# A change to a kernel

A Trainium2 kernel in Tile. Each change is traced through the code before it is run; then its result is given, and at the end why.

## The reference

~~~python
import jax, jax.numpy as jnp
from jax import lax
import numpy as np
D_MODEL = 1024
BATCH = 1
SEQ = 1024
DEPTH = 2
FOX_HEADS = 8
FOX_HEAD_DIM = 64
FOX_WIDTH = FOX_HEADS * FOX_HEAD_DIM
RET_HEADS = 4
RET_HEAD_DIM = 128
RET_WIDTH = RET_HEADS * RET_HEAD_DIM
MIX_WIDTH = FOX_WIDTH + RET_WIDTH
IN_COLS = 3 * FOX_WIDTH + FOX_HEADS + 4 * RET_WIDTH
D_FF = 4 * D_MODEL
Q_BLOCK = 128
RET_CHUNK = 128
ROPE_BASE = 10000.0
LN_EPS = 1e-5
GN_EPS = 1e-5
DEEPNORM_ALPHA = (2 * DEPTH) ** 0.25
DEEPNORM_BETA = (8 * DEPTH) ** -0.25
kernel_name = "fox_retention_hybrid_deepnorm"
SPLITS = [FOX_WIDTH, 2 * FOX_WIDTH, 3 * FOX_WIDTH, 3 * FOX_WIDTH + FOX_HEADS,
          3 * FOX_WIDTH + FOX_HEADS + RET_WIDTH, 3 * FOX_WIDTH + FOX_HEADS + 2 * RET_WIDTH,
          3 * FOX_WIDTH + FOX_HEADS + 3 * RET_WIDTH]
def layernorm(x, g, b):
    xf = x.astype(jnp.float32)
    mu = jnp.mean(xf, axis=-1, keepdims=True)
    var = jnp.mean(jnp.square(xf - mu), axis=-1, keepdims=True)
    y = (xf - mu) * lax.rsqrt(var + LN_EPS)
    return (y * g + b).astype(x.dtype)
def rotary(x):
    s, d = x.shape[1], x.shape[-1]
    half = d // 2
    inv_freq = ROPE_BASE ** (-jnp.arange(half, dtype=jnp.float32) / half)
    ang = jnp.arange(s, dtype=jnp.float32)[:, None] * inv_freq[None, :]
    cos = jnp.cos(ang)[None, :, None, :]
    sin = jnp.sin(ang)[None, :, None, :]
    x1, x2 = x[..., :half].astype(jnp.float32), x[..., half:].astype(jnp.float32)
    return jnp.concatenate([x1 * cos - x2 * sin, x1 * sin + x2 * cos], axis=-1).astype(x.dtype)
def fox_attention(q, k, v, log_f):
    b, s, h, d = q.shape
    n_blocks = s // Q_BLOCK
    scale = d ** -0.5
    c = jnp.cumsum(log_f.astype(jnp.float32), axis=1).transpose(0, 2, 1)
    qb = q.reshape(b, n_blocks, Q_BLOCK, h, d).transpose(1, 0, 2, 3, 4)
    cb = c.reshape(b, h, n_blocks, Q_BLOCK).transpose(2, 0, 1, 3)
    key_pos = jnp.arange(s)
    def block(args):
        i, q_i, c_i = args
        scores = jnp.einsum('bqhd,bkhd->bhqk', q_i, k).astype(jnp.float32) * scale
        bias = c_i[..., :, None] - c[..., None, :]
        q_pos = i * Q_BLOCK + jnp.arange(Q_BLOCK)
        causal = key_pos[None, :] <= q_pos[:, None]
        logits = jnp.where(causal, scores + bias, -jnp.inf)
        p = jax.nn.softmax(logits, axis=-1)
        return jnp.einsum('bhqk,bkhd->bqhd', p.astype(v.dtype), v)
    out = lax.map(block, (jnp.arange(n_blocks), qb, cb))
    return out.transpose(1, 0, 2, 3, 4).reshape(b, s, h * d)
def retention_chunkwise(q, k, v, gamma):
    b, s, h, dk = q.shape
    dv = v.shape[-1]
    n_chunks = s // RET_CHUNK
    log_g = jnp.log(gamma)
    idx = jnp.arange(RET_CHUNK, dtype=jnp.float32)
    diff = idx[:, None] - idx[None, :]
    decay_mask = jnp.where(diff >= 0,
                           jnp.exp(log_g[:, None, None] * jnp.maximum(diff, 0.0)), 0.0)
    xi = jnp.exp(log_g[:, None] * (idx + 1.0))[..., None]
    zeta = jnp.exp(log_g[:, None] * (RET_CHUNK - 1.0 - idx))[..., None]
    chunk_decay = jnp.exp(log_g * RET_CHUNK)[:, None, None]
    def to_chunks(t):
        return t.reshape(b, n_chunks, RET_CHUNK, h, t.shape[-1]).transpose(1, 0, 3, 2, 4)
    def step(state, inp):
        q_i, k_i, v_i = inp
        inner = jnp.einsum('bhqd,bhkd->bhqk', q_i, k_i) * decay_mask
        o = (jnp.einsum('bhqk,bhkv->bhqv', inner, v_i)
             + jnp.einsum('bhqd,bhdv->bhqv', q_i * xi, state))
        state = chunk_decay * state + jnp.einsum('bhkd,bhkv->bhdv', k_i * zeta, v_i)
        return state, o
    state0 = jnp.zeros((b, h, dk, dv), jnp.float32)
    _, out = lax.scan(step, state0, (to_chunks(q), to_chunks(k), to_chunks(v)))
    return out.transpose(1, 0, 3, 2, 4).reshape(b, s, h, dv)
def head_groupnorm(x, g):
    xf = x.astype(jnp.float32)
    mu = jnp.mean(xf, axis=-1, keepdims=True)
    var = jnp.mean(jnp.square(xf - mu), axis=-1, keepdims=True)
    return ((xf - mu) * lax.rsqrt(var + GN_EPS) * g).astype(x.dtype)
def hybrid_layer(x, w_in, w_out, w_ff1, w_ff2, ln1_g, ln1_b, ln2_g, ln2_b, b_forget, ret_gn_g, gamma):
    b, s, _ = x.shape
    proj = jnp.einsum('bsd,dc->bsc', x, w_in)
    fq, fk, fv, f_logit, rq, rk, rv, rg = jnp.split(proj, SPLITS, axis=-1)
    fshape = (b, s, FOX_HEADS, FOX_HEAD_DIM)
    log_f = jax.nn.log_sigmoid((f_logit + b_forget).astype(jnp.float32))
    fox_out = fox_attention(fq.reshape(fshape), fk.reshape(fshape), fv.reshape(fshape), log_f)
    rshape = (b, s, RET_HEADS, RET_HEAD_DIM)
    q_r = rotary(rq.reshape(rshape))
    k_r = rotary(rk.reshape(rshape)) * (RET_HEAD_DIM ** -0.5)
    ret = retention_chunkwise(q_r, k_r, rv.reshape(rshape), gamma)
    ret = head_groupnorm(ret, ret_gn_g).reshape(b, s, RET_WIDTH).astype(x.dtype)
    ret_out = jax.nn.silu(rg) * ret
    mixed = jnp.concatenate([fox_out.astype(x.dtype), ret_out], axis=-1)
    mix = jnp.einsum('bsc,cd->bsd', mixed, w_out)
    x = layernorm(DEEPNORM_ALPHA * x + mix, ln1_g, ln1_b)
    hid = jnp.square(jax.nn.relu(jnp.einsum('bsd,df->bsf', x, w_ff1)))
    ff = jnp.einsum('bsf,fd->bsd', hid, w_ff2)
    return layernorm(DEEPNORM_ALPHA * x + ff, ln2_g, ln2_b)
def setup_inputs(seed: int = 0) -> dict:
    key = jax.random.key(seed)
    ks = jax.random.split(key, 12)
    f32 = jnp.float32
    x = jax.random.normal(ks[0], (BATCH, SEQ, D_MODEL), f32)
    w_in = jax.random.normal(ks[1], (DEPTH, D_MODEL, IN_COLS), f32) * D_MODEL ** -0.5
    col = jnp.arange(IN_COLS)
    is_value = (((col >= SPLITS[1]) & (col < SPLITS[2]))
                | ((col >= SPLITS[5]) & (col < SPLITS[6])))
    w_in = w_in * jnp.where(is_value, DEEPNORM_BETA, 1.0).astype(f32)
    w_out = jax.random.normal(ks[2], (DEPTH, MIX_WIDTH, D_MODEL), f32) * (MIX_WIDTH ** -0.5 * DEEPNORM_BETA)
    w_ff1 = jax.random.normal(ks[3], (DEPTH, D_MODEL, D_FF), f32) * (D_MODEL ** -0.5 * DEEPNORM_BETA)
    w_ff2 = jax.random.normal(ks[4], (DEPTH, D_FF, D_MODEL), f32) * (D_FF ** -0.5 * DEEPNORM_BETA)
    ln1_g = 1.0 + 0.02 * jax.random.normal(ks[5], (DEPTH, D_MODEL), f32)
    ln1_b = 0.02 * jax.random.normal(ks[6], (DEPTH, D_MODEL), f32)
    ln2_g = 1.0 + 0.02 * jax.random.normal(ks[7], (DEPTH, D_MODEL), f32)
    ln2_b = 0.02 * jax.random.normal(ks[8], (DEPTH, D_MODEL), f32)
    b_forget = jax.random.uniform(ks[9], (DEPTH, FOX_HEADS), f32, 1.0, 5.0)
    ret_gn_g = 1.0 + 0.02 * jax.random.normal(ks[10], (DEPTH, RET_HEADS, RET_HEAD_DIM), f32)
    return {"x": x, "w_in": w_in, "w_out": w_out, "w_ff1": w_ff1, "w_ff2": w_ff2,
            "ln1_g": ln1_g, "ln1_b": ln1_b, "ln2_g": ln2_g, "ln2_b": ln2_b,
            "b_forget": b_forget, "ret_gn_g": ret_gn_g}
def reference(x, w_in, w_out, w_ff1, w_ff2, ln1_g, ln1_b, ln2_g, ln2_b, b_forget, ret_gn_g):
    gamma = 1.0 - jnp.exp2(-5.0 - jnp.arange(RET_HEADS, dtype=jnp.float32))
    for layer in range(DEPTH):
        x = hybrid_layer(x, w_in[layer], w_out[layer], w_ff1[layer], w_ff2[layer],
                         ln1_g[layer], ln1_b[layer], ln2_g[layer], ln2_b[layer],
                         b_forget[layer], ret_gn_g[layer], gamma)
    return x
_drawn_inputs = setup_inputs
def setup_inputs(seed=0):
    import zlib
    import numpy as np
    out = dict(_drawn_inputs(seed))
    spreads = {}
    factors = {'ret_gn_g': 8.0}
    for name, (base, spread) in spreads.items():
        noise = np.random.default_rng([zlib.crc32(name.encode()), seed]).standard_normal(out[name].shape)
        drawn = base * np.exp(spread * noise) if base else spread * noise
        out[name] = __import__('jax').numpy.asarray(drawn.astype(out[name].dtype))
    for name, factor in factors.items():
        out[name] = (out[name] * factor).astype(out[name].dtype)
    return out
~~~

## The kernel

This version passes the check below. Parts that the changes do not touch are left out, as marked.

~~~python
from contextlib import ExitStack
import numpy as np
import concourse.bass as bass
import concourse.tile as tile
from concourse import mybir
from concourse._compat import with_exitstack
F32 = mybir.dt.float32
F32R = mybir.dt.float32r
BF16 = mybir.dt.bfloat16
AF = mybir.ActivationFunctionType
ALU = mybir.AluOpType
PSUM = bass.MemoryType.PSUM
DRAM = bass.MemoryType.DRAM
P = 128
S = 1024
D = 1024
L = 2
FH, FD = 8, 64
RH, RD = 4, 128
NT = S // P
C_FQ, C_FK, C_FV = 0, 512, 1024
C_RQ, C_RK, C_RV, C_RG = 1544, 2056, 2568, 3080
ALPHA = (2 * L) ** 0.25
EPS = 1e-5
# ... lines 25 to 34 stand in the diff
    ang = np.arange(S, dtype=np.float32)[:, None] * inv.astype(np.float32)[None, :]
    rope = np.stack([np.cos(ang), np.sin(ang)], axis=1).astype(np.float32)
    eye = np.eye(P, dtype=np.float32)
    j, i = np.meshgrid(np.arange(P), np.arange(P), indexing="ij")
    keep = (j <= i).astype(np.float32)
# ... lines 40 to 49 left out
def hybrid_trunk(ctx: ExitStack, tc, x, w_in, w_out, w_ff1, w_ff2, ln1_g, ln1_b, ln2_g, ln2_b,
                 b_forget, ret_gn_g, cst_d, rope_d, out):
    nc = tc.nc
    A, V, G, PE, SP = nc.scalar, nc.vector, nc.gpsimd, nc.tensor, nc.sync
    cp = ctx.enter_context(tc.tile_pool(name="cp", bufs=1))
    act = ctx.enter_context(tc.tile_pool(name="act", bufs=ACT_SLOTS))
    wp = ctx.enter_context(tc.tile_pool(name="wp", bufs=RING))
    dp = ctx.enter_context(tc.tile_pool(name="dp", bufs=1, space=DRAM))
    ps_mm = ctx.enter_context(tc.tile_pool(name="psmm", bufs=2, space=PSUM))
    ps_qk = ctx.enter_context(tc.tile_pool(name="psqk", bufs=2, space=PSUM))
    ps_tr = ctx.enter_context(tc.tile_pool(name="pstr", bufs=2, space=PSUM))
    ps_pv = ctx.enter_context(tc.tile_pool(name="pspv", bufs=2, space=PSUM))
    cst = cp.tile([P, 576], F32, tag="cst", name="cst")
    SP.dma_start(cst, cst_d)
    ident = cst[:, 0:128]
    keep2 = cst[:, 128:384]
    gq = cst[:, 512:544]
    gk = cst[:, 544:576]
    ibf = cp.tile([P, P], BF16, tag="ibf", name="ibf")
    V.tensor_copy(ibf, ident)
    mbf = cp.tile([P, P], BF16, tag="mbf", name="mbf")
# ... lines 71 to 77 stand in the diff
    v_d = dp.tile([S, FH, 2, FD], F32R, tag="v_d", name="v_d")
    c_d = dp.tile([FH, S], F32, tag="c_d", name="c_d")
    r_d = dp.tile([S, RH * RD], F32, tag="r_d", name="r_d")
    x_d = dp.tile([S, D], F32, tag="x_d", name="x_d")
    uid = [0]
    def nm(s):
        uid[0] += 1
        return f"{s}_{uid[0]}"
    rot = [0]
    def bank():
        rot[0] += 1
# ... lines 89 to 94 stand in the diff
            V.tensor_tensor(lo, src, hi.bitcast(F32), op=ALU.subtract)
        else:
            A.mul(hi, src, scale)
            V.scalar_tensor_tensor(lo, src, scale, hi.bitcast(F32), op0=ALU.mult, op1=ALU.subtract)
    specs, order = {}, []
    def spec(key, ap):
        specs[key] = ap
        order.append(key)
    for l in range(L):
        wi = w_in[l].rearrange("(k p) c -> p k c", p=P)
        wo = w_out[l].rearrange("(k p) c -> p k c", p=P)
        w1 = w_ff1[l].rearrange("(k p) c -> p k c", p=P)
# ... lines 107 to 111 left out
        for r in range(2):
            for name, c0 in (("rq", C_RQ), ("rk", C_RK), ("rg", C_RG), ("rv", C_RV)):
                block((name, r), c0 + 256 * r, 256)
        for p in range(FH // 2):
            for name, c0 in (("fq", C_FQ), ("fk", C_FK)):
                spec((l, name, p), wi[:, :, c0 + 128 * p : c0 + 128 * p + 128])
# ... lines 118 to 130 stand in the diff
        key = order[emitted[0]]
        emitted[0] += 1
        src = specs[key]
        _, kk, cc = src.shape
        st = wp.tile([P, kk, cc], F32, tag="wst", name=nm("wst"), bufs=2)
        SP.dma_start(st, src)
        hi = wp.tile([P, kk, cc], F32R, tag="whi", name=nm("whi"))
        lo = wp.tile([P, kk, cc], F32R, tag="wlo", name=nm("wlo"))
        split(hi, lo, st)
        loaded[key] = (hi, lo)
    def weight(*key):
        while emitted[0] < min(len(order), place[key] + 1 + AHEAD):
            load_next()
        return loaded.pop(key)
    def mm3(ps, lhs, rhs, ks, first=True, last=True):
        n = len(ks)
        for i, k in enumerate(ks):
            for j, (a, b) in enumerate(((1, 0), (0, 1), (0, 0))):
                PE.matmul(ps, lhs(a, k), rhs(b, k), start=first and i == 0 and j == 0,
                          stop=last and i == n - 1 and j == 2)
# ... lines 151 to 154 left out
        def tile(self, part, g, h):
            key = (part, g, h)
            if key not in self.t:
                self.t[key] = self.pool.tile([P, 4, 512], F32R, tag=self.tag, name=nm(self.tag))
            return self.t[key]
        def at(self, part, k, t0, n):
            t = self.t[(part, k // 4, t0 // 512)]
            return t[:, k % 4, t0 % 512 : t0 % 512 + n]
    def transpose_in(dst, src, tt, groups=2):
        for g in range(groups):
            tr = ps_tr.tile([P, 4, P], F32, tag="tr", name=nm("tr"))
            for j in range(4):
                PE.transpose(tr[:, j, :], src[:, (4 * g + j) * P : (4 * g + j + 1) * P], ident)
            o = (tt % 4) * P
            split(dst.tile(0, g, tt // 4)[:, :, o : o + P], dst.tile(1, g, tt // 4)[:, :, o : o + P], tr)
    def rstd_of(pool, mv, n):
        sd = pool.tile([P, n], F32, tag="sd", name=nm("sd"), bufs=2)
        G.tensor_scalar(sd, mv[:, :, 1], EPS, 1.0, op0=ALU.add, op1=ALU.mult)
        rs = pool.tile([P, n], F32, tag="rs", name=nm("rs"), bufs=2)
        G.tensor_tensor(rs, sd, half[:, 0:n], op=ALU.pow)
# ... lines 175 to 205 stand in the diff
        z = pool.tile([P, NT, FH], F32, tag="z", name=nm("z"), bufs=1)
        for tt in range(NT):
            ps = bank()
            mm3(ps[:, 0:264], lambda a, k: xT.at(a, k, tt * P, P), lambda b, k: wv[k // 4][b][:, k % 4, :], range(8))
            store(ps[:, 0:256], tt, 1, 4)
            V.tensor_tensor(z[:, tt, :], ps[:, 256:264], bf, op=ALU.add)
        return z
    def forget_sums(z, pool):
# ... lines 214 to 217 left out
        na, e, u, d, ru, ln, sp = (t(s) for s in ("f_na", "f_e", "f_u", "f_d", "f_ru", "f_ln", "f_sp"))
        V.scalar_tensor_tensor(na, zf, -1.0, zf, op0=ALU.mult, op1=ALU.min)
        A.activation(e, na, AF.Exp)
        V.tensor_scalar(u, e, 1.0, None, op0=ALU.add)
        V.scalar_tensor_tensor(d, u, -1.0, e, op0=ALU.add, op1=ALU.subtract)
        V.reciprocal(ru, u)
        A.activation(ln, u, AF.Ln)
        V.tensor_tensor(d, d, ru, op=ALU.mult)
# ... lines 226 to 239 stand in the diff
            for tp in range(NT // 2):
                ps = bank()
                for j in range(2):
# ... lines 243 to 250 stand in the diff
                rb = pool.tile([P, 2, 2, 2, 64], F32, tag="rb", name=nm("rb"), bufs=2)
                for j in range(2):
                    tt = 2 * tp + j
                    for h in range(2):
                        sc = gt[:, tt * RH + 2 * r + h : tt * RH + 2 * r + h + 1]
                        for o, tab in ((ra, cos), (rb, sin)):
                            V.scalar_tensor_tensor(o[:, j, h], p4[:, j, h], sc,
                                                   tab[:, tt, :].unsqueeze(1).broadcast_to([P, 2, 64]),
                                                   op0=ALU.mult, op1=ALU.mult)
                nat = pool.tile([P, 2, 2, 2, 64], F32, tag="n" + name, name=nm("n" + name), bufs=4 if natural is not None else 2)
                for j in range(2):
                    G.tensor_tensor(nat[:, j, :, 0, :], ra[:, j, :, 0, :], rb[:, j, :, 1, :], op=ALU.subtract)
# ... lines 263 to 275 stand in the diff
        kT = rotate("rk", gk, kn)
        gates = []
        for tp, ps in project("rg"):
            gt = pool.tile([P, 2, 256], F32, tag="gt", name=nm("gt"), bufs=4)
            A.activation(gt.rearrange("p a b -> p (a b)"), ps, AF.Silu)
# ... lines 281 to 327 stand in the diff
                ps = ps_mm.tile([P, 512], F32, tag="mm", name=nm("mm"))
# ... lines 329 to 339 stand in the diff
            t = pool.tile([P, RH * RD], F32, tag="rl", name=nm("rl"), bufs=1)
# ... lines 341 to 350 stand in the diff
            for part in range(2):
                kt = pool.tile([P, S], F32R, tag=f"ks{part}", name=nm("ks"), bufs=2)
# ... lines 353 to 421 stand in the diff
            cos = pool.tile([P, NT, 64], F32, tag="cos", name=nm("cos"))
# ... lines 423 to 467 stand in the diff
            if c < 4:
                return mix[c][:, part, t0 : t0 + n]
            return mr.at(part, c - 4, t0, n)
        with tc.tile_pool(name=f"p3_{l}", bufs=1) as pool:
            acc = []
            for tp in range(NT // 2):
                if tp == 0:
                    a = pool.tile([P, 2, D], F32, tag="acc", name=nm("acc"))
# ... lines 476 to 480 left out
            lg = pool.tile([P, D], F32, tag="lg", name=nm("lg"))
            lb = pool.tile([P, D], F32, tag="lb", name=nm("lb"))
# ... lines 483 to 488 left out
                        x1T.t[(part, g, hf)] = pool.tile([P, 4, 512], F32R, tag="x1T", name=nm("x1T"), bufs=8)
            stats = pool.tile([P, NT, 2, 6], F32, tag="stats", name=nm("stats"))
            for dq in range(4):
                w = {g: weight(l, "wo", dq, g) for g in (1, 0)}
                for tp in range(NT // 2):
# ... lines 494 to 497 left out
                    zz = acc[tp][:, :, 256 * dq : 256 * dq + 256]
                    V.scalar_tensor_tensor(zz, zz, ALPHA, ps.rearrange("p (j n) -> p j n", j=2), op0=ALU.mult, op1=ALU.add)
                    if dq % 2 == 1:
                        for j in range(2):
                            V.bn_stats(stats[:, 2 * tp + j, dq // 2, :], acc[tp][:, j, 512 * (dq // 2) : 512 * (dq // 2) + 512])
# ... lines 503 to 555 stand in the diff
        layer(l, xT, nxt)
        xT = nxt
_INS = ['x', 'w_in', 'w_out', 'w_ff1', 'w_ff2', 'ln1_g', 'ln1_b', 'ln2_g', 'ln2_b', 'b_forget', 'ret_gn_g']
def kernel(**inputs):
# ... lines 560 to 563 left out
    def put(name, a):
        arrays[name] = a
        args.append(nc.dram_tensor(name, a.shape, mybir.dt.from_np(a.dtype), kind="ExternalInput").ap())
# ... lines 567 to 572 left out
    args.append(nc.dram_tensor("out_0_dram", (S, D), F32, kind="ExternalOutput").ap())
# ... lines 574 to 577 left out
~~~

## The check

Each version is built for the chip and then run in the instruction-level simulator with its race detector on. The run must end, and the outputs must be finite and agree with the reference within bounds. A version can fail by a data race, a semaphore race, a deadlock, NaN or inf, wrong values, a read of memory that it has not written, or a refusal by the build. The simulator fills memory that was never written with NaN and refuses most reads of bytes that still belong to an earlier tile. Tile gives a tile its slot at its first write; tiles of one tag take their slots in the order in which the code first writes them, while other ready work may be reordered; a deadlock over slots is found when the kernel is built. The race detector takes semaphore waits and drains, with what follows from them, as order. Queue order serves between TensorE's matmuls and transposes, except in the row-tile case below; on another engine it does not order a compute instruction's write after an earlier compute instruction's read, whatever the distance. It also counts as data races, when nothing orders them, two engines on one PSUM bank and 32-partition quadrant, reads included; two matmuls from different row tiles of one tiling mode into one bank and quadrant; and two Pool instructions in which different Q7 cores both read or both write the same 16 partitions, the cores being counted from each operand's start partition. A wait on an engine's compute instruction covers its earlier compute instructions. Most reads of SBUF or PSUM bytes last written under another tensor's name are refused, padding included.

## Change 1, to the kernel above

~~~diff
--- before.py
+++ after.py
@@ -25,10 +25,21 @@
 NEG = -1.0e30
 BIG = 3.0e38
 NM = 32
-CH = 2
+CHUNKS = [[2 * c, 2 * c + 1] for c in range(14)] + [[28, 29, 30, 31]]
+CUT1 = 0
+CUT2 = 0
+CUT_FROM = 5
+LN_LAG = 1
+TR_LAG = 2
 ACT_SLOTS = 11
 RING = 4
 AHEAD = 2
+SC_BUFS = 4
+PT_BUFS = 3
+DEPTH = 1
+LAG = 2
+FILL = (18, 18, 18, 18, 18, 18, 4, 4)
+QK_STEPS = 36
 def _consts():
     half = RD // 2
     inv = np.float32(10000.0) ** (-np.arange(half, dtype=np.float32) / np.float32(half))
@@ -71,7 +82,7 @@
     V.tensor_copy(mbf, cst[:, 384:512])
     half = cp.tile([P, 2], F32, tag="half", name="half")
     V.memset(half, -0.5)
-    ones = cp.tile([FH, S], F32, tag="ones", name="ones")
+    ones = cp.tile([FH, 512], F32, tag="ones", name="ones")
     V.memset(ones, 1.0)
     q_d = dp.tile([FH, 2, FD, S], F32R, tag="q_d", name="q_d")
     k_d = dp.tile([FH, 2, FD, S], F32R, tag="k_d", name="k_d")
@@ -89,6 +100,22 @@
         if rot[0] % 2:
             return ps_mm.tile([P, 512], F32, tag="mm", name=nm("mm"))
         return ps_qk.tile([P, 512], F32, tag="qk", name=nm("qk"))
+    waiting = []
+    def defer(n, fn):
+        waiting.append([n, fn])
+    def tick():
+        now = []
+        for it in waiting:
+            it[0] -= 1
+            if it[0] <= 0:
+                now.append(it)
+        for it in now:
+            waiting.remove(it)
+        for it in now:
+            it[1]()
+    def settle():
+        while waiting:
+            tick()
     def split(hi, lo, src, scale=1.0):
         if scale == 1.0:
             A.copy(hi, src)
@@ -118,13 +145,12 @@
         for dq in range(4):
             for g in (1, 0):
                 spec((l, "wo", dq, g), wo[:, 4 * g : 4 * g + 4, 256 * dq : 256 * dq + 256])
-        for c in range(NM // CH + 1):
-            if c < NM // CH:
-                for m in range(CH * c, CH * c + CH):
+        for i, c in enumerate(CHUNKS):
+            for cc in CHUNKS[0:2] if i == 0 else CHUNKS[i + 1 : i + 2]:
+                for m in cc:
                     spec((l, "w1", m), w1[:, :, P * m : P * m + P])
-            if c > 0:
-                for m in range(CH * (c - 1), CH * c):
-                    spec((l, "w2", m), w_ff2[l][P * m : P * m + P, :].unsqueeze(1))
+            for m in c:
+                spec((l, "w2", m), w_ff2[l][P * m : P * m + P, :].unsqueeze(1))
     place = {k: n for n, k in enumerate(order)}
     loaded, emitted = {}, [0]
     def load_next():
@@ -175,31 +201,35 @@
         nb = pool.tile([P, n], F32, tag="nb", name=nm("nb"), bufs=2)
         V.scalar_tensor_tensor(nb, mv[:, :, 0], -1.0, rs, op0=ALU.mult, op1=ALU.mult)
         return rs, nb
-    def layernorm(pool, z, st, g, b):
+    def layernorm(pool, z, st, g, b, cut=0):
         mv = pool.tile([P, 1, 2], F32, tag="mv", name=nm("mv"), bufs=2)
         V.bn_aggr(mv[:, 0, :], st)
         rs, nb = rstd_of(pool, mv, 1)
         A.activation(z, z, AF.Identity, bias=nb, scale=rs)
         V.tensor_tensor(z, z, g, op=ALU.mult)
-        V.tensor_tensor(z[:, 0:512], z[:, 0:512], b[:, 0:512], op=ALU.add)
-        G.tensor_tensor(z[:, 512:1024], z[:, 512:1024], b[:, 512:1024], op=ALU.add)
+        if cut:
+            V.tensor_tensor(z[:, 0:cut], z[:, 0:cut], b[:, 0:cut], op=ALU.add)
+        G.tensor_tensor(z[:, cut:D], z[:, cut:D], b[:, cut:D], op=ALU.add)
     def rows(ap, n):
         return ap.partition_broadcast(n)
-    def project_values(l, xT, pool):
+    def project_values(l, xT, pool, prepare):
         wv = [weight(l, "va", g) for g in range(2)]
         def store(ps, t0, nt, h0):
             vt = pool.tile([P, nt, 4, 2, FD], F32R, tag="vt", name=nm("vt"), bufs=2)
-            src = ps.rearrange("p (t h d) -> p t h d", t=nt, h=4)
-            split(vt[:, :, :, 0, :], vt[:, :, :, 1, :], src)
+            src = ps.rearrange("p (a b d) -> p a b d", b=2, d=FD)
+            v4 = vt.rearrange("p t (a b) s d -> p (t a) (b s) d", b=2)
+            split(v4[:, :, 0:4:3, :], v4[:, :, 1:3, :], src)
             dst = v_d[t0 * P : (t0 + nt) * P, h0 : h0 + 4, :, :]
             SP.dma_start(dst.rearrange("(t p) h s d -> p t (h s d)", p=P).bitcast(F32),
                          vt.rearrange("p t h s d -> p t (h s d)").bitcast(F32))
         for tp in range(NT // 2):
+            prepare(tp + 1)
             ps = bank()
             for j in range(2):
                 mm3(ps[:, 256 * j : 256 * j + 256], lambda a, k: xT.at(a, k, (2 * tp + j) * P, P),
                     lambda b, k: wv[k // 4][b][:, k % 4, :], range(8))
             store(ps, 2 * tp, 2, 0)
+            tick()
         wv = [weight(l, "vb", g) for g in range(2)]
         bf = pool.tile([P, FH], F32, tag="bf", name=nm("bf"), bufs=1)
         SP.dma_start(bf, rows(b_forget[l], P))
@@ -226,14 +256,16 @@
         V.tensor_tensor(ln, ln, d, op=ALU.subtract)
         V.scalar_tensor_tensor(sp, zf, 0.0, ln, op0=ALU.min, op1=ALU.subtract)
         sums = pool.tile([FH, S], F32, tag="f_c", name=nm("f_c"), bufs=1)
-        for g in range(2):
-            tr = ps_tr.tile([FH, 512], F32, tag="tr", name=nm("tr"))
-            for j in range(4):
-                tt = 4 * g + j
-                PE.transpose(tr[:, j * P : (j + 1) * P], sp[:, tt * FH : (tt + 1) * FH], ident)
-            V.tensor_tensor_scan(sums[:, 512 * g : 512 * g + 512], ones[:, 0:512], tr,
-                                 0.0 if g == 0 else sums[:, 511:512], op0=ALU.mult, op1=ALU.subtract)
-        SP.dma_start(c_d, sums)
+        def finish():
+            for g in range(2):
+                tr = ps_tr.tile([FH, 512], F32, tag="tr", name=nm("tr"))
+                for j in range(4):
+                    tt = 4 * g + j
+                    PE.transpose(tr[:, j * P : (j + 1) * P], sp[:, tt * FH : (tt + 1) * FH], ident)
+                V.tensor_tensor_scan(sums[:, 512 * g : 512 * g + 512], ones, tr,
+                                     0.0 if g == 0 else sums[:, 511:512], op0=ALU.mult, op1=ALU.subtract)
+            SP.dma_start(c_d, sums)
+        defer(2, finish)
     def retention(l, r, xT, pool, cos, sin, gn):
         def project(name):
             w = [weight(l, (name, r), g) for g in range(2)]
@@ -243,8 +275,17 @@
                     mm3(ps[:, 256 * j : 256 * j + 256], lambda a, k: xT.at(a, k, (2 * tp + j) * P, P),
                         lambda b, k: w[k // 4][b][:, k % 4, :], range(8))
                 yield tp, ps
+                tick()
         def rotate(name, gt, natural):
             trans = []
+            def turn(nat):
+                tr = ps_tr.tile([P, 2, 2, P], F32, tag="tr", name=nm("tr"))
+                for h in range(2):
+                    for j in range(2):
+                        PE.transpose(tr[:, h, j, :], nat[:, j, h].rearrange("p a d -> p (a d)"), ident)
+                tq = pool.tile([P, 2, 2, P], F32, tag="t" + name, name=nm("t" + name), bufs=4)
+                A.copy(tq, tr)
+                trans.append(tq)
             for tp, ps in project(name):
                 p4 = ps.rearrange("p (t h a d) -> p t h a d", t=2, h=2, a=2)
                 ra = pool.tile([P, 2, 2, 2, 64], F32, tag="ra", name=nm("ra"), bufs=2)
@@ -263,13 +304,7 @@
                     G.tensor_tensor(nat[:, j, :, 1, :], ra[:, j, :, 1, :], rb[:, j, :, 0, :], op=ALU.add)
                 if natural is not None:
                     natural.append(nat)
-                tr = ps_tr.tile([P, 2, 2, P], F32, tag="tr", name=nm("tr"))
-                for h in range(2):
-                    for j in range(2):
-                        PE.transpose(tr[:, h, j, :], nat[:, j, h].rearrange("p a d -> p (a d)"), ident)
-                tq = pool.tile([P, 2, 2, P], F32, tag="t" + name, name=nm("t" + name), bufs=4)
-                A.copy(tq, tr)
-                trans.append(tq)
+                defer(2, lambda nat=nat: turn(nat))
             return trans
         qT = rotate("rq", gq, None)
         kn = []
@@ -281,47 +316,53 @@
             for j in range(2):
                 G.tensor_tensor(gt[:, j, :], gt[:, j, :], gn[:, 256 * r : 256 * r + 256], op=ALU.mult)
             gates.append(gt)
-        state = None
+        states = {}
+        def scores(tp, j, vt):
+            tt = 2 * tp + j
+            pa = ps_tr.tile([P, 512], F32, tag="tr", name=nm("tr"))
+            for h in range(2):
+                PE.matmul(pa[:, h * P : h * P + P], kT[tp][:, h, j, :], qT[tp][:, h, j, :], start=True, stop=True)
+            if tt < NT - 1:
+                for h in range(2):
+                    PE.matmul(pa[:, 256 + h * P : 256 + h * P + P], kn[tp][:, j, h].rearrange("p a d -> p (a d)"),
+                              vt[:, j, h, :], start=True, stop=True)
+            inner = pool.tile([P, 256], F32, tag="inner", name=nm("inner"), bufs=2)
+            V.tensor_tensor(inner, pa[:, 0:256], keep2, op=ALU.mult)
+            if tt < NT - 1:
+                states[tt + 1] = pool.tile([P, 256], F32, tag="state", name=nm("state"), bufs=3)
+                if tt == 0:
+                    V.tensor_copy(states[1], pa[:, 256:512])
+                else:
+                    V.tensor_tensor(states[tt + 1], states[tt], pa[:, 256:512], op=ALU.add)
+            return inner
+        def outputs(tp, j, vt, inner):
+            tt = 2 * tp + j
+            po = ps_pv.tile([P, 512], F32, tag="pv", name=nm("pv"))
+            for h in range(2):
+                hs = slice(h * P, h * P + P)
+                PE.matmul(po[:, hs], inner[:, hs], vt[:, j, h, :], start=True, stop=tt == 0)
+                if tt > 0:
+                    PE.matmul(po[:, hs], qT[tp][:, h, j, :], states[tt][:, hs], start=False, stop=True)
+            st = pool.tile([P, 2, 6], F32, tag="rst", name=nm("rst"), bufs=2)
+            mv = pool.tile([P, 2, 2], F32, tag="rmv", name=nm("rmv"), bufs=2)
+            for h in range(2):
+                V.bn_stats(st[:, h, :], po[:, h * P : h * P + P])
+                V.bn_aggr(mv[:, h, :], st[:, h, :])
+            rs, nb = rstd_of(pool, mv, 2)
+            on = pool.tile([P, 256], F32, tag="on", name=nm("on"), bufs=2)
+            for h in range(2):
+                hs = slice(h * P, h * P + P)
+                A.activation(on[:, hs], po[:, hs], AF.Identity, bias=nb[:, h : h + 1], scale=rs[:, h : h + 1])
+            G.tensor_tensor(on, on, gates[tp][:, j, :], op=ALU.mult)
+            SP.dma_start(r_d[tt * P : tt * P + P, 256 * r : 256 * r + 256], on)
+        def core(tp, vt):
+            inner = [scores(tp, j, vt) for j in range(2)]
+            defer(1, lambda: [outputs(tp, j, vt, inner[j]) for j in range(2)])
         for tp, ps in project("rv"):
-            vt = pool.tile([P, 2, 2, P], F32, tag="rvt", name=nm("rvt"), bufs=2)
+            vt = pool.tile([P, 2, 2, P], F32, tag="rvt", name=nm("rvt"), bufs=3)
             A.copy(vt.rearrange("p a b c -> p (a b c)"), ps)
-            for j in range(2):
-                tt = 2 * tp + j
-                pa = ps_tr.tile([P, 512], F32, tag="tr", name=nm("tr"))
-                for h in range(2):
-                    PE.matmul(pa[:, h * P : h * P + P], kT[tp][:, h, j, :], qT[tp][:, h, j, :], start=True, stop=True)
-                if tt < NT - 1:
-                    for h in range(2):
-                        PE.matmul(pa[:, 256 + h * P : 256 + h * P + P], kn[tp][:, j, h].rearrange("p a d -> p (a d)"),
-                                  vt[:, j, h, :], start=True, stop=True)
-                inner = pool.tile([P, 256], F32, tag="inner", name=nm("inner"), bufs=2)
-                V.tensor_tensor(inner, pa[:, 0:256], keep2, op=ALU.mult)
-                old = state
-                if tt < NT - 1:
-                    state = pool.tile([P, 256], F32, tag="state", name=nm("state"), bufs=2)
-                    if old is None:
-                        V.tensor_copy(state, pa[:, 256:512])
-                    else:
-                        V.tensor_tensor(state, old, pa[:, 256:512], op=ALU.add)
-                po = ps_pv.tile([P, 512], F32, tag="pv", name=nm("pv"))
-                for h in range(2):
-                    hs = slice(h * P, h * P + P)
-                    PE.matmul(po[:, hs], inner[:, hs], vt[:, j, h, :], start=True, stop=old is None)
-                    if old is not None:
-                        PE.matmul(po[:, hs], qT[tp][:, h, j, :], old[:, hs], start=False, stop=True)
-                st = pool.tile([P, 2, 6], F32, tag="rst", name=nm("rst"), bufs=2)
-                mv = pool.tile([P, 2, 2], F32, tag="rmv", name=nm("rmv"), bufs=2)
-                for h in range(2):
-                    V.bn_stats(st[:, h, :], po[:, h * P : h * P + P])
-                    V.bn_aggr(mv[:, h, :], st[:, h, :])
-                rs, nb = rstd_of(pool, mv, 2)
-                on = pool.tile([P, 256], F32, tag="on", name=nm("on"), bufs=2)
-                for h in range(2):
-                    hs = slice(h * P, h * P + P)
-                    A.activation(on[:, hs], po[:, hs], AF.Identity, bias=nb[:, h : h + 1], scale=rs[:, h : h + 1])
-                G.tensor_tensor(on, on, gates[tp][:, j, :], op=ALU.mult)
-                SP.dma_start(r_d[tt * P : tt * P + P, 256 * r : 256 * r + 256], on)
-    def project_qk(l, p, xT, pool):
+            defer(2, lambda tp=tp, vt=vt: core(tp, vt))
+    def project_qk(l, p, xT):
         for name, dst, scale in (("fq", q_d, FD**-0.5), ("fk", k_d, 1.0)):
             w = weight(l, name, p)
             for hf in range(2):
@@ -329,11 +370,12 @@
                 for k in range(8):
                     mm3(ps, lambda a, k: w[a][:, k, :], lambda b, k: xT.at(b, k, 512 * hf, 512), [k], k == 0, k == 7)
                     yield
-                ev = pool.tile([P, 2, 512], F32R, tag="ev", name=nm("ev"), bufs=1)
+                ev = wp.tile([P, 2, 512], F32R, tag="ev", name=nm("ev"), bufs=1)
                 split(ev[:, 0, :], ev[:, 1, :], ps, scale)
                 for a in range(2):
                     SP.dma_start(dst[2 * p + a, :, :, 512 * hf : 512 * hf + 512].rearrange("s d n -> d s n").bitcast(F32),
                                  ev[64 * a : 64 * a + 64].bitcast(F32))
+                tick()
                 yield
     def ret_transposes(mr, pool):
         for tt in range(NT):
@@ -341,10 +383,11 @@
             SP.dma_start(t, r_d[tt * P : tt * P + P, :])
             transpose_in(mr, t, tt, groups=1)
             yield
-    def attention(p, pool, vpad, mix, fill):
-        pv = [ps_pv.tile([P, 512], F32, tag="pv", name=nm("pv")) for _ in range(2)]
-        for e in range(2):
-            h = 2 * p + e
+    def attention(pool, mixes, fill, need):
+        pv, heads, pvq = {}, {}, []
+        def load(h):
+            if h % 2 == 0:
+                need(h // 2)
             qs = pool.tile([P, S], F32R, tag="qs", name=nm("qs"), bufs=2)
             SP.dma_start(qs.bitcast(F32), q_d[h].rearrange("s d n -> (s d) n").bitcast(F32))
             ks = []
@@ -353,69 +396,104 @@
                 for a in range(2):
                     SP.dma_start(kt[64 * a : 64 * a + 64].bitcast(F32), k_d[h, part].bitcast(F32))
                 ks.append(kt)
-            vp = vpad[e]
-            for a in range(2):
-                SP.dma_start(vp[:, :, a, 64 * e : 64 * e + 64].bitcast(F32),
-                             v_d[:, h, a, :].rearrange("(t p) d -> p t d", p=P).bitcast(F32))
+            vp = pool.tile([P, NT, P], F32R, tag="vp", name=nm("vp"), bufs=2)
+            SP.dma_start(vp.bitcast(F32), v_d[:, h].rearrange("(t p) s d -> p t (s d)", p=P).bitcast(F32))
             ncb = pool.tile([P, S], F32, tag="ncb", name=nm("ncb"), bufs=1)
             SP.dma_start(ncb, rows(c_d[h], P))
             ref = pool.tile([P, 4], F32, tag="ref", name=nm("ref"), bufs=2)
             G.tensor_scalar(ref, ncb.rearrange("p (a b) -> p a b", b=256)[:, :, 0], -1.0, 1.0, op0=ALU.mult, op1=ALU.mult)
-            for qq in range(4):
-                n = 256 * (qq + 1)
-                rel = pool.tile([P, S], F32, tag="rel", name=nm("rel"), bufs=2)
-                G.tensor_scalar(rel[:, 0:n], ncb[:, 0:n], ref[:, qq : qq + 1], 1.0, op0=ALU.add, op1=ALU.mult)
-                probs = []
-                for rb in (2 * qq, 2 * qq + 1):
-                    ne = (rb + 1) * P
-                    sc = pool.tile([P, S], F32, tag="sc", name=nm("sc"), bufs=3)
-                    mx = None
-                    for c0 in range(0, n, 512):
-                        w = min(512, n - c0)
-                        we = min(w, ne - c0)
-                        ps = ps_qk.tile([P, 512], F32, tag="qk", name=nm("qk"))
-                        last = c0 + w == n
-                        for part in range(2):
-                            PE.matmul(ps[:, 0:w], qs[:, rb * P : rb * P + P], ks[part][:, c0 : c0 + w],
-                                      start=part == 0, stop=part == 1 and not last)
-                        if last:
-                            o = rb * P - c0
-                            PE.matmul(ps[:, o : o + P], ibf, mbf, start=False, stop=True)
-                        m2 = pool.tile([P, 1], F32, tag="mx", name=nm("mx"), bufs=6)
-                        V.tensor_tensor_reduce(out=sc[:, c0 : c0 + we], in0=ps[:, 0:we], in1=rel[:, c0 : c0 + we], scale=-1.0,
-                                               scalar=BIG if mx is None else mx, op0=ALU.add, op1=ALU.min, accum_out=m2)
-                        mx = m2
-                    sm = pool.tile([P, 1], F32, tag="sm", name=nm("sm"), bufs=4)
-                    A.activation(sc[:, 0:ne], sc[:, 0:ne], AF.Exp, bias=mx, scale=-1.0, accum_out=sm)
-                    ri = pool.tile([P, 1], F32, tag="ri", name=nm("ri"), bufs=4)
-                    V.reciprocal(ri, sm)
-                    G.tensor_scalar(sc[:, 0:ne], sc[:, 0:ne], ri, 1.0, op0=ALU.mult, op1=ALU.mult)
-                    probs.append(sc)
-                for jp in range(qq + 1):
-                    diag = jp == qq
-                    tr = ps_tr.tile([P, 4, P], F32, tag="tr", name=nm("tr"))
-                    js = (2 * jp + 1, 2 * jp) if diag else (2 * jp, 2 * jp + 1)
-                    for i, j in enumerate(js):
-                        for rb in range(2):
-                            if diag and i == 0 and rb == 0:
-                                continue
-                            PE.transpose(tr[:, 2 * i + rb, :], probs[rb][:, j * P : j * P + P], ident)
-                    pt = [pool.tile([P, 4, P], F32R, tag=f"pt{a}", name=nm("pt"), bufs=3) for a in range(2)]
-                    f = 1 if diag else 0
-                    if diag:
-                        for a in range(2):
-                            G.memset(pt[a][:, 0, :].bitcast(F32), 0.0)
-                    split(pt[0][:, f:4, :], pt[1][:, f:4, :], tr[:, f:4, :])
-                    o = pv[qq // 2][:, (qq % 2) * 256 : (qq % 2) * 256 + 256]
-                    for i, j in enumerate(js):
-                        for s, (a, b) in enumerate(((1, 0), (0, 1), (0, 0))):
-                            PE.matmul(o, vp[:, j, a, :], pt[b][:, 2 * i : 2 * i + 2, :],
-                                      start=e == 0 and qq % 2 == 0 and jp == 0 and i == 0 and s == 0,
-                                      stop=e == 1 and qq % 2 == 1 and diag and i == 1 and s == 2)
-                if e == 1 and qq % 2 == 1:
-                    hs = slice(512 * (qq // 2), 512 * (qq // 2) + 512)
-                    split(mix[:, 0, hs], mix[:, 1, hs], pv[qq // 2])
-                fill(qq + 1)
+            heads[h] = (qs, ks, ncb, ref, vp)
+        def front(h, qq):
+            if h not in heads:
+                load(h)
+            qs, ks, ncb, ref, _ = heads[h]
+            n = 256 * (qq + 1)
+            rel = pool.tile([P, S], F32, tag="rel", name=nm("rel"), bufs=2)
+            G.tensor_scalar(rel[:, 0:n], ncb[:, 0:n], ref[:, qq : qq + 1], 1.0, op0=ALU.add, op1=ALU.mult)
+            probs = []
+            for rb in (2 * qq, 2 * qq + 1):
+                ne = (rb + 1) * P
+                sc = pool.tile([P, S], F32, tag="sc", name=nm("sc"), bufs=SC_BUFS)
+                mx = None
+                for c0 in range(0, n, 512):
+                    w = min(512, n - c0)
+                    we = min(w, ne - c0)
+                    ps = ps_qk.tile([P, 512], F32, tag="qk", name=nm("qk"))
+                    last = c0 + w == n
+                    for part in range(2):
+                        PE.matmul(ps[:, 0:w], qs[:, rb * P : rb * P + P], ks[part][:, c0 : c0 + w],
+                                  start=part == 0, stop=part == 1 and not last)
+                    if last:
+                        o = rb * P - c0
+                        PE.matmul(ps[:, o : o + P], ibf, mbf, start=False, stop=True)
+                    m2 = pool.tile([P, 1], F32, tag="mx", name=nm("mx"), bufs=6)
+                    V.tensor_tensor_reduce(out=sc[:, c0 : c0 + we], in0=ps[:, 0:we], in1=rel[:, c0 : c0 + we], scale=-1.0,
+                                           scalar=BIG if mx is None else mx, op0=ALU.add, op1=ALU.min, accum_out=m2)
+                    mx = m2
+                sm = pool.tile([P, 1], F32, tag="sm", name=nm("sm"), bufs=4)
+                A.activation(sc[:, 0:ne], sc[:, 0:ne], AF.Exp, bias=mx, scale=-1.0, accum_out=sm)
+                ri = pool.tile([P, 1], F32, tag="ri", name=nm("ri"), bufs=4)
+                V.reciprocal(ri, sm)
+                G.tensor_scalar(sc[:, 0:ne], sc[:, 0:ne], ri, 1.0, op0=ALU.mult, op1=ALU.mult)
+                probs.append(sc)
+            return probs
+        def back(h, qq, probs):
+            for jp in range(qq + 1):
+                diag = jp == qq
+                tr = ps_tr.tile([P, 4, P], F32, tag="tr", name=nm("tr"))
+                js = (2 * jp + 1, 2 * jp) if diag else (2 * jp, 2 * jp + 1)
+                for i, j in enumerate(js):
+                    for rb in range(2):
+                        if diag and i == 0 and rb == 0:
+                            continue
+                        PE.transpose(tr[:, 2 * i + rb, :], probs[rb][:, j * P : j * P + P], ident)
+                pt = [pool.tile([P, 4, P], F32R, tag=f"pt{a}", name=nm("pt"), bufs=PT_BUFS) for a in range(2)]
+                f = 1 if diag else 0
+                if diag:
+                    for a in range(2):
+                        G.memset(pt[a][:, 0, :].bitcast(F32), 0.0)
+                split(pt[0][:, f:4, :], pt[1][:, f:4, :], tr[:, f:4, :])
+                pvq.append((h, qq, jp, js, pt))
+                if len(pvq) > LAG:
+                    values(*pvq.pop(0))
+        def values(h, qq, jp, js, pt):
+            p, e = h // 2, h % 2
+            diag = jp == qq
+            hq = qq // 2
+            if (h, hq) not in pv:
+                pv[(h, hq)] = ps_pv.tile([P, 512], F32, tag="pv", name=nm("pv"))
+            ob = pv[(h, hq)]
+            vp = heads[h][4]
+            for i, j in enumerate(js):
+                for b in range(2):
+                    PE.matmul(ob[:, (qq % 2) * 256 : (qq % 2) * 256 + 256], vp[:, j, :], pt[b][:, 2 * i : 2 * i + 2, :],
+                              start=qq % 2 == 0 and jp == 0 and i == 0 and b == 0,
+                              stop=qq % 2 == 1 and diag and i == 1 and b == 1)
+            if qq % 2 == 1 and diag:
+                if p not in mixes:
+                    mixes[p] = act.tile([P, 2, S], F32R, tag="act", name=nm("mix"))
+                m = mixes[p]
+                own = slice(64 * e, 64 * e + 64)
+                oth = slice(64 - 64 * e, 128 - 64 * e)
+                hs = slice(512 * hq, 512 * hq + 512)
+                ot = pool.tile([P, 512], F32, tag="ot", name=nm("ot"), bufs=2)
+                A.copy(ot, ob)
+                ox = pool.tile([P, 512], F32, tag="ox", name=nm("ox"), bufs=2)
+                SP.dma_start(ox[own], ot[oth])
+                V.tensor_tensor(ot[own], ot[own], ox[own], op=ALU.add)
+                split(m[own, 0, hs], m[own, 1, hs], ot[own])
+        steps = [(h, qq) for h in range(FH) for qq in range(4)]
+        pend = []
+        for st in steps:
+            pend.append((st, front(*st)))
+            fill(*st)
+            if len(pend) > DEPTH:
+                (h, qq), probs = pend.pop(0)
+                back(h, qq, probs)
+        for (h, qq), probs in pend:
+            back(h, qq, probs)
+        while pvq:
+            values(*pvq.pop(0))
     def layer(l, xT, nxt):
         src = x if l == 0 else x_d
         with tc.tile_pool(name=f"p1_{l}", bufs=1) as pool:
@@ -423,45 +501,52 @@
             sin = pool.tile([P, NT, 64], F32, tag="sin", name=nm("sin"))
             rp = rope_d.rearrange("(t p) s d -> p t s d", p=P)
             gn = pool.tile([P, RH * RD], F32, tag="gn", name=nm("gn"))
+            staged = {}
+            def fetch(tp):
+                xs = act.tile([P, 2, D], F32, tag="act", name=nm("xs"))
+                for j in range(2):
+                    SP.dma_start(xs[:, j, :], x[(2 * tp + j) * P : (2 * tp + j + 1) * P, :])
+                staged[tp] = xs
+            def prepare(tp):
+                if l == 0 and tp < NT // 2:
+                    for j in range(2):
+                        transpose_in(xT, staged[tp][:, j, :], 2 * tp + j)
             if l == 0:
-                for tp in range(NT // 2):
-                    xs = act.tile([P, 2, D], F32, tag="act", name=nm("xs"))
-                    for j in range(2):
-                        SP.dma_start(xs[:, j, :], x[(2 * tp + j) * P : (2 * tp + j + 1) * P, :])
-                    for j in range(2):
-                        transpose_in(xT, xs[:, j, :], 2 * tp + j)
+                fetch(0)
+                load_next()
+                load_next()
+                for tp in range(1, NT // 2):
+                    fetch(tp)
+                prepare(0)
             SP.dma_start(cos, rp[:, :, 0, :])
             SP.dma_start(sin, rp[:, :, 1, :])
             SP.dma_start(gn, rows(ret_gn_g[l].rearrange("h d -> (h d)"), P))
-            z = project_values(l, xT, pool)
+            z = project_values(l, xT, pool, prepare)
             forget_sums(z, pool)
             for r in range(2):
                 retention(l, r, xT, pool, cos, sin, gn)
-        mix = []
+            for _ in project_qk(l, 0, xT):
+                pass
+            settle()
+        mix = {}
         mr = Tokens(act, "act")
         with tc.tile_pool(name=f"p2_{l}", bufs=1) as pool:
-            vpad = []
-            for e in range(2):
-                vp = pool.tile([P, NT, 2, P], F32R, tag=f"vp{e}", name=nm("vp"))
-                V.memset(vp[:, :, :, 64 * (1 - e) : 64 * (1 - e) + 64].bitcast(F32), 0.0)
-                vpad.append(vp)
-            for _ in project_qk(l, 0, xT, pool):
-                pass
             def rest():
                 for p in range(1, FH // 2):
-                    yield from project_qk(l, p, xT, pool)
+                    yield from project_qk(l, p, xT)
                 yield from ret_transposes(mr, pool)
             work = rest()
-            def fill(n):
-                for _ in range(2 * n):
+            done = [0, 0.0]
+            def fill(h, qq):
+                done[1] += FILL[h] * (qq + 1) / 10
+                while done[0] < done[1]:
+                    done[0] += 1
                     next(work, None)
-            for p in range(FH // 2):
-                m = act.tile([P, 2, S], F32R, tag="act", name=nm("mix"))
-                attention(p, pool, vpad, m, fill)
-                mix.append(m)
-                if p == FH // 2 - 2:
-                    for _ in range(36 * (p + 1)):
-                        pass
+            def need(p):
+                while done[0] < QK_STEPS * p:
+                    done[0] += 1
+                    next(work, None)
+            attention(pool, mix, fill, need)
             for _ in work:
                 pass
         def mixed(part, c, t0, n):
@@ -503,53 +588,70 @@
                     if dq == 3:
                         for j in range(2):
                             tt = 2 * tp + j
-                            layernorm(pool, acc[tp][:, j, :], stats[:, tt], lg, lb)
-                            transpose_in(x1T, acc[tp][:, j, :], tt)
+                            zt = acc[tp][:, j, :]
+                            defer(LN_LAG, lambda zt=zt, tt=tt: (
+                                layernorm(pool, zt, stats[:, tt], lg, lb, CUT1),
+                                defer(TR_LAG, lambda: transpose_in(x1T, zt, tt))))
+                        tick()
             lg2 = pool.tile([P, D], F32, tag="lg", name=nm("lg"))
             lb2 = pool.tile([P, D], F32, tag="lb", name=nm("lb"))
             SP.dma_start(lg2, rows(ln2_g[l], P))
             SP.dma_start(lb2, rows(ln2_b[l], P))
             stats2 = pool.tile([P, NT, 2, 6], F32, tag="stats2", name=nm("stats2"))
-            def ff1(m):
-                w = weight(l, "w1", m)
-                hid = act.tile([P, 2, S], F32R, tag="act", name=nm("hid"))
-                for hf in range(2):
-                    hs = slice(512 * hf, 512 * hf + 512)
-                    ps = bank()
-                    mm3(ps, lambda a, k: w[a][:, k, :], lambda b, k: x1T.at(b, k, 512 * hf, 512), range(8))
-                    r = pool.tile([P, 512], F32, tag="relu", name=nm("relu"), bufs=1)
-                    A.activation(r, ps, AF.Relu)
-                    A.activation(hid[:, 0, hs], r, AF.Square)
-                    G.tensor_tensor(r, r, r, op=ALU.mult)
-                    V.tensor_tensor(hid[:, 1, hs], r, hid[:, 0, hs].bitcast(F32), op=ALU.subtract)
-                return hid
-            def ff2(c, hids):
-                w = [weight(l, "w2", CH * c + i) for i in range(CH)]
+            ws, hid = {}, {}
+            def ff1(m, hf):
+                if hf == 0:
+                    ws[m] = weight(l, "w1", m)
+                    hid[m] = act.tile([P, 2, S], F32R, tag="act", name=nm("hid"))
+                w = ws[m]
+                hs = slice(512 * hf, 512 * hf + 512)
+                ps = bank()
+                mm3(ps, lambda a, k: w[a][:, k, :], lambda b, k: x1T.at(b, k, 512 * hf, 512), range(8))
+                r = pool.tile([P, 512], F32, tag="relu", name=nm("relu"), bufs=1)
+                A.activation(r, ps, AF.Relu)
+                A.activation(hid[m][:, 0, hs], r, AF.Square)
+                G.tensor_tensor(r, r, r, op=ALU.mult)
+                V.tensor_tensor(hid[m][:, 1, hs], r, hid[m][:, 0, hs].bitcast(F32), op=ALU.subtract)
+                tick()
+            def ff2(ms):
+                w = {m: weight(l, "w2", m) for m in ms}
+                final = ms[-1] == NM - 1
                 for tt in range(NT):
                     z = acc[tt // 2][:, tt % 2, :]
                     for dh in range(2):
                         ds_ = slice(512 * dh, 512 * dh + 512)
                         ps = bank()
-                        mm3(ps, lambda a, f: hids[f][:, a, tt * P : tt * P + P], lambda b, f: w[f][b][:, 0, ds_], range(CH))
-                        if c == 0:
+                        mm3(ps, lambda a, f: hid[f][:, a, tt * P : tt * P + P], lambda b, f: w[f][b][:, 0, ds_], ms)
+                        if ms[0] == 0:
                             V.scalar_tensor_tensor(z[:, ds_], z[:, ds_], ALPHA, ps, op0=ALU.mult, op1=ALU.add)
                         else:
                             V.tensor_tensor(z[:, ds_], z[:, ds_], ps, op=ALU.add)
-                        if c == NM // CH - 1:
+                        if final:
                             V.bn_stats(stats2[:, tt, dh, :], z[:, ds_])
-                    if c == NM // CH - 1:
-                        layernorm(pool, z, stats2[:, tt], lg2, lb2)
-                        if nxt is None:
-                            SP.dma_start(out[tt * P : tt * P + P, :], z)
-                        else:
-                            SP.dma_start(x_d[tt * P : tt * P + P, :], z)
-                            transpose_in(nxt, z, tt)
-            prev = None
-            for c in range(NM // CH + 1):
-                cur = [ff1(m) for m in range(CH * c, CH * c + CH)] if c < NM // CH else None
-                if prev is not None:
-                    ff2(c - 1, prev)
-                prev = cur
+                    if final:
+                        def end(z=z, tt=tt):
+                            layernorm(pool, z, stats2[:, tt], lg2, lb2, CUT2 if tt < CUT_FROM or nxt is not None else 512)
+                            if nxt is None:
+                                SP.dma_start(out[tt * P : tt * P + P, :], z)
+                            else:
+                                SP.dma_start(x_d[tt * P : tt * P + P, :], z)
+                                defer(TR_LAG, lambda: transpose_in(nxt, z, tt))
+                        defer(LN_LAG, end)
+                        tick()
+                if final and nxt is None:
+                    settle()
+            for hf in range(2):
+                for c in CHUNKS[0:2]:
+                    for m in c:
+                        ff1(m, hf)
+                if hf == 0:
+                    settle()
+            for i, c in enumerate(CHUNKS):
+                if i > 0 and i + 1 < len(CHUNKS):
+                    for m in CHUNKS[i + 1]:
+                        for hf in range(2):
+                            ff1(m, hf)
+                ff2(c)
     xT = Tokens(act, "act")
     for l in range(L):
         nxt = Tokens(act, "act") if l + 1 < L else None
~~~

### Trace

1. Hunks in order.
- Constants: `CHUNKS` has 14 pairs plus `[28, 29, 30, 31]`; lags and buffer counts are new.
- `ones` shrinks to [8, 512].
- `defer`/`tick`/`settle` form a list of delayed closures.
- The spec order of `w1`/`w2` follows `CHUNKS`.
- `layernorm` takes `cut`.
- `store` permutes hi/lo for odd heads; `prepare` interleaves the transposes.
- `forget_sums`, `rotate` and the retention core are deferred; `state` and `rvt` get 3 buffers.
- `ev` moves to `wp`.
- Attention becomes load/front/back/values, with `vp` [P, 8, 128], `ot` and `ox`.
- p1 has staged `xs`; p2 has `fill`/`need`; p3 defers layernorm and transposes, and FF is re-chunked.

2. Delay arithmetic. `tick` decrements, removes due items, then runs them. An entry pushed during a tick is not in `now`. So `LN_LAG = 1` followed by `tick()` runs at once, and `TR_LAG = 2` runs two ticks later. Loop variables are bound by `nat=nat`, `tp=tp, vt=vt`, `zt=zt, tt=tt` and `z=z, tt=tt`; `core` binds its own `tp` and `vt`.

3. Value layout. `v4` merges (b s): 0 = even hi slot, 1 = even second, 2 = odd first, 3 = odd second. `0:4:3` receives hi, `1:3` receives lo. Even heads are [hi, lo], odd heads [lo, hi]. With nt=2, `src` is [P,4,2,64], and a = 2t + h//2 matches `(t a)`. With nt=1 it is [P,2,2,64]. The strides merge: t 512, a 256; b 128, s 64.

4. Does PV put the result in the right rows? `vp[:, j, :]` gives 128 output rows. For e=0, rows 0-63 are hi·p and rows 64-127 lo·p; for e=1 it is reversed. `own` is always the hi half. The DMA brings `ot[oth]` to `ox[own]`, then `V.tensor_tensor(ot[own], ot[own], ox[own])` adds. Both inputs start in one quadrant, and only the written half of `ox` is read. The sum now also holds lo·lo, which is harmless. The two heads fill both halves of `m` before `mixed` reads it.

5. PSUM flags in `values`. `start` is set once per (h, hq), at an even qq with jp=0, i=0, b=0. The Trainium skill's PSUM page says this clears the whole bank over the written quadrants, so the odd qq's first write to columns 256-511 overwrites. For qq=0, js=(1,0): `pt` slot 0 is memset to zero and slots 1-3 come from the split, so all 256 columns are defined. `A.copy(ot, ob)` evacuates before the third `pv` tile needs a slot.

6. Attention buffers. Two fronts are outstanding, giving 4 `sc` tiles against `SC_BUFS = 4`. `pvq` pops at 3, so three `pt` pairs suffice. `load(h+1)` is called before `back(h,3)`, with two slots for `qs`, `ks` and `vp`. The single `ncb` has had its last reader in `front(h,3)`. When `load(h+2)` comes, `back(h+1,2)` has been emitted, so head h's values are gone.

7. Are q and k written before `load` reads them? One `project_qk` yields 2·2·9 = 36 times, the last after its DMAs and tick. `need(p)` forces 36p steps. Head 2 needs 36 and head 6 needs 108. Fill gives 18 a head; a rounding overshoot only advances one step. `project_qk` for pair 0 is done in p1.

8. Retention drains. For rq, `turn` 3 runs in the first rk tick, and rk's last in the first rg tick, so qT and kT are complete before `core(0)`. `core(0)` runs at the tick after rv tp=1; the next tick runs `core(1)` and then `outputs(0)`. Suspicion: `inner` has 2 buffers, and `core(1)` writes inner 2 before `outputs(0)` releases inner 0. The release needs only PE products of inner 0 with `vt` into `po` (a separate pool), all already written. None depends on inner 2 or on `tr`. `states[4]` likewise waits for `outputs(0)`'s second product. Other ready work may pass, so there is no cycle.

9. `rvt`: vt 3 is written after the tick running `outputs(0)`; three slots fit. r=0's `core(3)` runs at r=1's first tick and `outputs(3)` at the second, before later q turns need old qT[3]; `nrk` and `gt` are refilled later still. For r=1, `project_qk` ticks four times and `settle()` stands inside the p1 pool.

10. Act slots in p1, layer 0. Four `xs` plus four half-0 xT tiles make 8. `prepare(2)` adds four after xs 0 and 1 have had their last reads, giving 10 of 11. tp=1 reads tokens from `prepare(1)`, emitted in tp=0. In p2: xT 8 plus mixes 0-2 is 11; mix 3 comes with head 6, after step 108, when xT is done. Later, 4 mixes and 4 `mr` tiles fit.

11. p3 transposes. tp 0 and 1 are transposed by the tick of tp=3, so x1T half 0 is written before hf=0; the rest run in `ff1` ticks, and `settle()` precedes hf=1. All first layernorms are emitted before `lg2` and `lb2` reuse the slots. The residual update of `acc` by `ff2` follows the transposes.

12. Weights. In hf=0, w1 0..3 hold all four ring slots; w2 0 and 1 wait for the hf=1 matmuls, which need no further weight. Order afterwards is w2 0,1; w1 4,5; w2 2,3, as used. At the end w1 28..31, w2 26,27, w2 28..31 match both loops. The next layer's `va` splits wait for the last `ff2`, which does not need them.

13. Last `ff2`, layer 0: four hids, four half-0 `nxt` tiles and, if acc 1-3 lie in `act` (those lines are left out), three more: 11. TR4 at tick 6 wants four half-1 tiles and gets acc[1]'s slot; the rest wait for tt=7's matmuls. Those use mm/qk banks, ready hids and weights, and no `tr`. They can go ahead, and the hids then free four.

14. Transposes of tt=6 and 7 survive into layer 1 and run at its ticks tp=0 and tp=1, before tp=3 reads them. They read `acc[3]`, whose allocation is left out; the printed `if tp == 0` branch sends only acc[0] to p3's pool. Nothing printed puts acc[3] there.

15. Space, bytes. cp 4,896; act 90,112; wp 10·4,224 + 4,096 = 46,336; fixed 141,344. p2: 84,480, total 225,824. p3: 84,992 (acc, lg, lb, x1T, stats, relu, small), total 226,336, plus anything in left-out lines. The former p3 total was 224,288, already above 208 KiB, so this build does not withhold the full descriptor scratch. Active SBUF is 229,376, which is 3,040 bytes above this total, before whatever scratch the build still withholds. p1 is smaller.

16. `layernorm` with cut 0 adds all 1024 columns on GpSimd, SBUF only; with 512 the halves are disjoint. `ones` [8,512] matches the scan.

17. Nothing printed fails. The riskiest access is the deferred read of `acc[3]` across p3's end, closed as far as printed by the `if tp == 0` branch; the riskiest arithmetic is hi/lo by head parity, closed by `0:4:3` with `own`. Residual risks are space and slot order. The forecast is a pass.

Verdict before the run: it passes the check (chance of passing: 84 in 100).

### Result

The version passed the check.

## Why change 1 passed

A near version produced NaN or inf:

~~~text
NonfiniteError: k_d_89 has 32768 nan elements, 50%
~~~

From that version to this one:

~~~diff
--- before.py
+++ after.py
@@ -39,5 +39,6 @@
 DEPTH = 1
 LAG = 2
-FILL = (16, 16, 16, 16, 16, 16, 8, 8)
+FILL = (18, 18, 18, 18, 18, 18, 4, 4)
+QK_STEPS = 36
 def _consts():
     half = RD // 2
@@ -383,7 +384,9 @@
             transpose_in(mr, t, tt, groups=1)
             yield
-    def attention(pool, mixes, fill):
+    def attention(pool, mixes, fill, need):
         pv, heads, pvq = {}, {}, []
         def load(h):
+            if h % 2 == 0:
+                need(h // 2)
             qs = pool.tile([P, S], F32R, tag="qs", name=nm("qs"), bufs=2)
             SP.dma_start(qs.bitcast(F32), q_d[h].rearrange("s d n -> (s d) n").bitcast(F32))
@@ -540,5 +543,9 @@
                     done[0] += 1
                     next(work, None)
-            attention(pool, mix, fill)
+            def need(p):
+                while done[0] < QK_STEPS * p:
+                    done[0] += 1
+                    next(work, None)
+            attention(pool, mix, fill, need)
             for _ in work:
                 pass
~~~

The easiest place to break is the emission order between `project_qk`, which writes `q_d` and `k_d`, and `load(h)`, which reads them. From the code, one pair takes 36 steps: q and k, two halves each, nine yields. The DMAs of a half are issued in its ninth step. A read emitted before its write has no earlier write to depend on.

In the near version `FILL` is 16, and a head adds 16·(1+2+3+4)/10 = 16. `front(2, 0)` calls `load(2)` after 32 steps (33 at most by rounding). Steps 1 to 27 finish both q halves and k's first half; k's second half reaches DRAM only in step 36. So `k_d[2, part]`, 64 × 1024 elements, lacks 64 × 512 = 32768, which is 50%. This matches the message; head 2 is likely, since the message names only the tensor.

Here `FILL` gives 18 a head, so 36, 72 and 108 steps precede heads 2, 4 and 6. `need(h // 2)` in `load`, with `while done[0] < QK_STEPS * p`, makes those counts hold whatever `FILL` says. With `FILL` alone, or `need` alone: not run. Pair 0 is written in full in p1.

The trace in hindsight. Step 7 decided it: 36 yields a pair, the last after the DMAs, and `need(p)` forcing 36, 72 and 108. Step 17 names `acc[3]` and the hi/lo parity as riskiest instead; the near version's run points to the order closed in step 7. The counts of steps 6, 8 and 10 and the byte totals of step 15 recount the same. Steps 13 and 14 rest on the left-out `acc` allocation, and step 15 on the printed tiles alone. The pass settles for this build the open doubts about space, slot order and the transposes carried into layer 1; it settles nothing about the chip.

To carry over. When a generator that writes DRAM tiles is paced by a fill budget, count the steps taken before each load against the step that issues the last write. Look for a line that forces that count.
